# A change to a kernel

A Trainium2 kernel in raw Bass for eight cores. Each change is traced through the code before it is run; then its result is given, and at the end why.

## The inputs

From the reference program:

~~~python
D_MODEL = 2048
BATCH = 2
SEQ = 8192
DEPTH = 1
MIX_WIDTH = D_MODEL
HEAD_DIM = 128
POOL_WINDOWS = (2, 4, 8, 16)
N_POOL_GROUPS = len(POOL_WINDOWS)
POOL_WIDTH = MIX_WIDTH // 4
POOL_GROUP_DIM = POOL_WIDTH // N_POOL_GROUPS
ATTN_WIDTH = MIX_WIDTH - POOL_WIDTH
N_ATTN_HEADS = ATTN_WIDTH // HEAD_DIM
DILATION_PAIRS = ((128, 1), (512, 4), (2048, 16))
N_DIL_GROUPS = len(DILATION_PAIRS)
HEADS_PER_GROUP = N_ATTN_HEADS // N_DIL_GROUPS
BLOCK = 128
D_FF = ((8 * D_MODEL // 3 + 255) // 256) * 256
D_PLE = 256
NUM_BUCKETS = 32
MAX_EXACT = NUM_BUCKETS // 2
MAX_DISTANCE = 2048
EPS = 1e-6
NEG_INF = -1e30
IN_PROJ_WIDTH = POOL_WIDTH + 3 * ATTN_WIDTH
kernel_name = "hymba_pool_dilated_attn_swiglu_ple"
def setup_inputs(seed: int = 0) -> dict:
    key = jax.random.key(seed)
    ks = jax.random.split(key, 16)
    f32 = jnp.float32
    nrm = lambda k, shape, fan_in: jax.random.normal(k, shape, f32) * (fan_in ** -0.5)
    gain = lambda k, shape: 1.0 + 0.05 * jax.random.normal(k, shape, f32)
    return {
        "x": jax.random.normal(ks[0], (BATCH, SEQ, D_MODEL), f32),
        "p": jax.random.normal(ks[1], (DEPTH, BATCH, SEQ, D_PLE), f32),
        "rel_bias": 0.5 * jax.random.normal(ks[2], (NUM_BUCKETS, N_ATTN_HEADS), f32),
        "norm_mix_g": gain(ks[3], (DEPTH, D_MODEL)),
        "w_in": nrm(ks[4], (DEPTH, D_MODEL, IN_PROJ_WIDTH), D_MODEL),
        "pool_w": nrm(ks[5], (DEPTH, N_POOL_GROUPS, POOL_GROUP_DIM, POOL_GROUP_DIM), POOL_GROUP_DIM),
        "pool_scale": gain(ks[6], (DEPTH, POOL_WIDTH)),
        "w_out": nrm(ks[7], (DEPTH, MIX_WIDTH, D_MODEL), MIX_WIDTH),
        "norm_ffn_g": gain(ks[8], (DEPTH, D_MODEL)),
        "w_gate": nrm(ks[9], (DEPTH, D_MODEL, D_FF), D_MODEL),
        "w_up": nrm(ks[10], (DEPTH, D_MODEL, D_FF), D_MODEL),
        "w_down": nrm(ks[11], (DEPTH, D_FF, D_MODEL), D_FF),
        "norm_ple_g": gain(ks[12], (DEPTH, D_MODEL)),
        "w_ple_gate": nrm(ks[13], (DEPTH, D_MODEL, D_MODEL), D_MODEL),
        "w_ple_proj": nrm(ks[14], (DEPTH, D_PLE, D_MODEL), D_PLE),
        "final_norm_g": gain(ks[15], (D_MODEL,)),
    }
~~~

## The kernel

This version passes the check below. Parts that the changes do not touch are left out, as marked.

~~~python
import numpy as np
from contextlib import ExitStack
import concourse.bass as bass
import concourse.mybir as mybir
from concourse.bass_utils import run_bass_kernel_spmd
F32 = mybir.dt.float32
BF16 = mybir.dt.bfloat16
AF = mybir.ActivationFunctionType
ALU = mybir.AluOpType
NT = 2048
D = 2048
KC = 16
DFF = 5632
TT = 1024
EPS = 1e-6
QSCALE = float(128 ** -0.5)
NEG = -1e30
GD = (1, 4, 16)
NB = TT // 128
PARTS = ((0, 12), (12, 12), (24, 12), (36, 8))
G_FFN, G_PLE, G_FIN, G_MIX = range(4)
REGION = (1, 2, 3, 1, 0, 1, 2, 3)
RING3 = (0, 3, 2, 1)
OUT_K = tuple(k for k in range(1, 16) if k not in (7, 11, 15)) + (7, 11, 15, 0)
def gate_order():
    units = [(2 * ap + e, b) for ap in range(2) for b in range(NB) for e in range(2)]
    order = []
    for n in range(len(units) + 2):
        if n < len(units):
            order.append(("pg",) + units[n])
        if n >= 2:
            order.append(("pp",) + units[n - 2])
    return order
GATES = gate_order()
class Signal:
    def __init__(self, nc, stack, name, counts):
        self.sem = stack.enter_context(nc.semaphore(name))
        self.value = 0
        self.at = counts.setdefault(name, {})
        self.counted = "end" in self.at
    def tick(self, event, by=1):
        self.value += by
        self.at[event] = self.value
        self.at["end"] = self.value
        return by
    def when(self, event="end"):
        return self.at[event] if self.counted else 1
# ... lines 48 to 62 left out
def head_groups(g, j):
    return [("K", g, j, c) for c in ((4, 0, 1, 2, 3) if g == 1 else range(4))] + [("Q", g, j, c) for c in range(4)]
# ... lines 65 to 77 left out
def spread(steps, slots):
    fill = {}
    for s, k in zip(steps, slots):
        fill.setdefault(k, []).append(s)
    return fill
def in_halves(steps):
    return [("H", s, part) for s in steps for part in range(2)]
# ... lines 85 to 126 left out
def blocks_of(p):
    return 2 * p, 2 * p + 1
def key_tile(g, blk):
    return 2 * blk if g == 2 else blk // 4 * 5 + blk % 4 if g == 1 else blk
def value_tiles(g, blk):
    if g == 2:
        return blk, 16 + blk
    return key_tile(g, blk), key_tile(g, blk) + 1
def value_place(g, b):
    if g == 2:
        return b, b < 16, b % 16
    if g == 1:
        return (5 * b, True, b) if b < 4 else ((b - 4) // 4 * 5 + 1 + (b - 4) % 4, False, b - 4)
    return b, b == 0, b - 1
def build(counts):
    nc = bass.Bass("TRN2", target_bir_lowering=False)
    def din(name, shape):
        return nc.dram_tensor(name, shape, F32, kind="ExternalInput").ap()
# ... lines 145 to 160 left out
    out_d = nc.dram_tensor("out", [NT, D], F32, kind="ExternalOutput").ap()
    num_d = nc.dram_tensor("num_d", [2, 4, 128, NT], F32, kind="Internal").ap()
    stat_d = nc.dram_tensor("stat_d", [4, 2, 3, NT], F32, kind="Internal").ap()
    f_d = nc.dram_tensor("f_d", [4, 9, NT], BF16, kind="Internal").ap()
    mix_d = nc.dram_tensor("mix_d", [KC, 128, NT], BF16, kind="Internal").ap()
# ... lines 166 to 168 left out
    def wview(w, r0, nk, c0, ncols):
        return w[r0:r0 + nk * 128, c0:c0 + ncols].rearrange("(k p) n -> p k n", p=128)
    with ExitStack() as st:
        def sb(stack, name, shape, dt):
            return stack.enter_context(nc.sbuf_tensor(name, shape, dt))
        def signal(name):
            return Signal(nc, st, name, counts)
# ... lines 176 to 180 left out
        bank = [st.enter_context(nc.psum_tensor(f"bank{i}", [128, 512], F32)) for i in range(8)]
# ... lines 182 to 199 left out
        V = [None] * 3
# ... lines 201 to 219 left out
        with ExitStack() as s2:
# ... lines 221 to 241 left out
            P = [sb(s2, f"P{i}", [128, 512], BF16) for i in range(2)]
            PT = [sb(s2, f"PT{i}", [128, 512], BF16) for i in range(2)]
# ... lines 244 to 286 left out
        frow_in = signal("frow_in")
        nums_in = [signal(f"nums_in{i}") for i in range(2)]
        fin_dve = signal("fin_dve")
        y_out = [signal(f"y_out{i}") for i in range(2)]
        poolw_in = signal("poolw_in")
        rcnt_in = signal("rcnt_in")
# ... lines 293 to 295 left out
        end2 = [fill, copy_act, copy_dve, *bm_in, bias_dve, exp_act, pt_dve, num_act, *num_out, stat_out, fac_in,
                fac_dve, fac_act, f_out, frow_in, *nums_in, fin_dve, *y_out, poolw_in, rcnt_in, post_dve, *mo_out]
        wpp_in = signal("wpp_in")
        mix_in = [signal(f"mix_in{p}") for p in range(NB // 2)]
# ... lines 300 to 314 left out
        order = full_order()
        steps = [s[1] if s[0] == "H" else s for s in order if s[0] != "H" or s[2] == 1]
        pair_no = {s[1:]: n for n, s in enumerate(s for s in order if s[0] == "S")}
        head_no = {(g, j): (2 - g) * 4 + j for g in range(3) for j in range(4)}
# ... lines 319 to 323 left out
        def slab_of(s):
            return ("U",) if s[0] in ("U", "UH") else ("K", 0) if s[0] == "KH" else s[:2]
        def copier(s):
            if s[0] in ("Q", "U", "UH", "KH", "MIX"):
                return copy_act
            if s[0] == "ST":
                return copy_dve
            return copy_act if s[-1] % 2 == 0 else copy_dve
# ... lines 332 to 335 left out
        def out_order(tt):
            if tt == 0:
                first = [(a, b) for a in range(2) for b in range(NB)]
            else:
                first = [(a, b) for b in range(NB) for a in range(2)]
            return first + [(a, b) for b in range(NB) for a in (2, 3)]
# ... lines 342 to 366 left out
        def freed3(key):
            if key[0] in ("out", "dn"):
                return h_dve, key
            if key[0] in ("g", "pg"):
                return gate_act, key
            return (prod_dve, key) if key[0] == "u" else (gated_dve, key)
        def unit_end(unit):
            return (prod_dve, ("u",) + unit[1:]) if unit[0] == "g" else (h_dve, unit)
        place, before, reader = {}, {}, {}
        def put(key, n, sig, event):
            place[key] = n
            before[key] = reader.get(n)
            reader[n] = (sig, event)
# ... lines 380 to 405 left out
        def bank3(key):
            return bank[place[key]]
        def query_place(g, j, c):
            buf = qb[head_no[g, j] % 2][:, :]
            if g == 2:
                return buf.rearrange("p (r i) -> p r i", r=16)[:, :, 32 * c:32 * c + 32]
            if g == 1:
                return buf.rearrange("p (r b a i) -> p r b a i", r=4, b=4, a=4)[:, :, c, :, :]
            return buf.rearrange("p (b r i) -> p b r i", b=16, r=16)[:, 4 * c:4 * c + 4, :, :]
        def query_source(g, src):
            if g == 2:
                return src.rearrange("p (i r) -> p r i", r=16)
            if g == 1:
                return src.rearrange("p (i a r) -> p r a i", a=4, r=4)
            return src.rearrange("p (b i r) -> p b r i", b=4, r=16)
        def keys_of(g, j):
            return k2[j][:, :, :, :].rearrange("p r h i -> p (r h i)") if g == 2 else kb[head_no[g, j] - 4]
        def key_place(g, j, c):
            if g == 2:
                if c < 4:
                    return k2[j][:, 4 * c:4 * c + 4, 0, :]
                return k2[j][:, :, 1, 32 * (c - 4):32 * (c - 4) + 32]
            buf = kb[head_no[g, j] - 4]
            if g == 1:
                return buf[:, :].rearrange("p (r b i) -> p r b i", r=4, b=5)[:, :, 0 if c == 4 else 1 + c, :]
            return buf[:, 128 + 512 * c:640 + 512 * c]
        def key_source(g, c, src):
            if g == 2:
                return src.rearrange("p (r i) -> p r i", r=4) if c < 4 else src.rearrange("p (i r) -> p r i", r=16)
            if g == 1:
                return src.rearrange("p (i r) -> p r i", r=4)
            return src
        def sums_place(g, j, t):
            if g == 2:
                return numq[t % 4][:, :]
            if g == 1:
                return numq[t % 4][:, :].rearrange("p (a b i) -> p a b i", a=4, b=4)
            return num0[j % 2][:, :].rearrange("p (r b i) -> p r b i", r=16, i=8)[:, :, 4 * t:4 * t + 4, :]
        def sums_source(g, src):
            if g == 2:
                return src
            if g == 1:
                return src.rearrange("p (b a i) -> p a b i", a=4, b=4)
            return src.rearrange("p (b r i) -> p r b i", b=4, r=16)
        def tensor_program():
# ... lines 451 to 453 left out
            def group(key):
                if before[key]:
                    sig, event = before[key]
                    pe.wait_ge(sig.sem, sig.when(event))
                return bank[place[key]]
            def slab(s):
                key = slab_of(s)
                if key not in seen:
                    pe.wait_ge(w_ld[slot_of[key]].sem, w_ld[slot_of[key]].when(key))
                    seen.add(key)
                return wr[slot_of[key]][:, :].rearrange("p (k n) -> p k n", k=KC)
            def copied(kind, g, j=None):
                key = (kind, g) if j is None else (kind, g, j)
                for sig in (copy_act, copy_dve):
                    if (sig,) + key in last_copy:
                        pe.wait_ge(sig.sem, sig.when(last_copy[(sig,) + key]))
            def turned_x(n):
                pe.wait_ge(xT_act.sem, xT_act.when(n))
                pe.wait_ge(xT_dve.sem, xT_dve.when(n))
            for s in order:
# ... lines 474 to 485 left out
                elif s[0] in ("K", "Q"):
# ... lines 487 to 498 left out
                    for kc in ks:
                        t = pe.matmul(bk[:, :], wv[:, kc, :], src[:, kc], start=(kc == 0), stop=(kc == KC - 1))
                    if opened is not False:
                        t.then_inc(fill.sem, fill.tick(s))
                elif s[0] == "V":
# ... lines 504 to 600 left out
            def slab3(key):
                n = slab_no[key]
                landed = w_ld[RING3[n % 4]]
                pe.wait_ge(landed.sem, landed.when(key))
                return wr[RING3[n % 4]]
            def by_token(key, src, b, wv, nk):
                bk = group(key)
                for kk in range(nk):
                    t = pe.matmul(bk[:, :], src[:, kk, :], wv[:, kk, :], start=(kk == 0), stop=(kk == nk - 1))
                t.then_inc(fill3.sem, fill3.tick(key))
# ... lines 611 to 624 left out
            def turn(kind, tt, b):
                pe.wait_ge(hb_dve.sem, hb_dve.when((kind, tt, b)))
                for half in range(2):
                    for sig, event in turned[-2:]:
                        pe.wait_ge(sig.sem, sig.when(event))
                    bv = bank[6 + half][:, :].bitcast(BF16)
                    for k in range(8):
                        c = (8 * half + k) * 128
                        t = pe.transpose(bv[:, k * 128:(k + 1) * 128], hb[b % 2][:, c:c + 128], identb[:])
                    t.then_inc(fill3.sem, fill3.tick((kind, tt, b, half)))
                turned.append((hn_act, (kind, tt, b, 1)))
# ... lines 636 to 687 left out
            def mean_of_x(n):
                c = n // 4
                if c in (3, 5, 6, 7):
                    old = {3: 0, 5: 3, 6: 1, 7: 2}[c]
                    sc.wait_ge(fill.sem, fill.when(("V", 2, 4 * old + 3)))
                    sc.wait_ge(tail_pool.sem, tail_pool.when(4 * old + 3))
                sc.wait_ge(x_in[n % 4].sem, x_in[n % 4].when(n))
                c0 = REGION[c] * 512 + n % 4 * 128
                sc.activation(xnT[:, :, c0:c0 + 128], x[n % 4][:, :].rearrange("p (k n) -> p k n", k=KC), AF.Square,
                              scale=float(D ** -0.5), accum_out=ssx[:, n:n + 1]
                              ).then_inc(mean_x.sem, mean_x.tick(n))
# ... lines 699 to 754 left out
                                  ).then_inc(fac_act.sem, fac_act.tick(j))
                elif s[0] == "UH":
                    sc.wait_ge(fill.sem, fill.when(s))
                    sc.copy(uh[:, :, :].rearrange("p c n -> p (c n)"), bank[place[s]][:, 0:64]
                            ).then_inc(copy_act.sem, copy_act.tick(s))
                elif s[0] == "KH":
                    sc.wait_ge(fill.sem, fill.when(s))
                    sc.copy(hk[:, :, :].rearrange("p j n -> p (j n)"), bank[place[s]][:, :]
                            ).then_inc(copy_act.sem, copy_act.tick(s))
                elif s[0] == "U":
                    n = pool_no[s[1:]]
                    if n >= 2:
                        sc.wait_ge(post_dve.sem, post_dve.when(pool_at[n - 2]))
                    elif n == 0:
                        sc.wait_ge(fill.sem, fill.when(("UH",)))
                    sc.wait_ge(fill.sem, fill.when(s))
                    sc.copy(u[n % 2][:, 16:528], bank[place[s]][:, :]).then_inc(copy_act.sem, copy_act.tick(s))
                elif s[0] == "MIX":
                    _, c, q = s
                    m = 1 if c == 1 else 0
                    src = bank[place[s]][:, :].rearrange("p (i r) -> p r i", r=16)
                    dst = mo[m][:, :].rearrange("p (r i) -> p r i", r=16)[:, :, 32 * q:32 * q + 32]
                    if (c, q) == (3, 0):
                        sc.wait_ge(const_sp.sem, const_sp.when())
                    if q == 0 and c in (2, 0):
                        sc.wait_ge(mo_out[0].sem, mo_out[0].when(3 if c == 2 else 2))
                    elif (c, q) == (1, 0):
                        sc.wait_ge(fill.sem, fill.when(("S", 0, 2, 7)))
                    sc.wait_ge(fill.sem, fill.when(s))
                    if c == 0:
                        if q == 0:
                            sc.wait_ge(fill.sem, fill.when(last_pv))
                        sc.activation(hnT[:, c, :].rearrange("p (r i) -> p r i", r=8)[:, :, 32 * q:32 * q + 32],
                                      src[:, 0:8, :], AF.Copy, scale=pscale[:, c:c + 1])
                        t = sc.activation(dst[:, 8:16, :], src[:, 8:16, :], AF.Copy, scale=pscale[:, c:c + 1])
                    else:
                        t = sc.activation(dst, src, AF.Copy, scale=pscale[:, c:c + 1])
                    t.then_inc(copy_act.sem, copy_act.tick(s))
            def mean(kind, n, tt, b, after):
                sc.wait_ge(h_dve.sem, h_dve.when(after))
                if kind != "F" and b < 2:
                    sc.wait_ge(fill3.sem, fill3.when(("F" if kind == "P" else "P", tt, 6 + b, 1)))
                elif kind != "Y" and b >= 2:
                    sc.wait_ge(fill3.sem, fill3.when((kind, tt, b - 2, 1)))
                if mean_act.value:
                    sc.wait_ge(mean_act.sem, mean_act.value)
                sc.activation(hb[b % 2][:], h[:, b, :], AF.Square, scale=float(D ** -0.5),
                              accum_out=ss[:, n, b:b + 1]).then_inc(mean_act.sem, mean_act.tick((kind, tt, b)))
            def copy_turned(kind, tt, b):
                for half in range(2):
                    sc.wait_ge(fill3.sem, fill3.when((kind, tt, b, half)))
                    sc.copy(hnT[:, 8 * half:8 * half + 8, b * 128:(b + 1) * 128],
                            bank[6 + half][:, :].bitcast(BF16).rearrange("p (k n) -> p k n", k=8)
                            ).then_inc(hn_act.sem, hn_act.tick((kind, tt, b, half)))
            def nonlinear(key, func):
                u = unit_no[key]
                if u >= 3:
                    sig, event = unit_end(units[u - 3])
                    sc.wait_ge(sig.sem, sig.when(event))
                sc.wait_ge(fill3.sem, fill3.when(key))
                sc.activation(sg[u % 3][:], bank3(key)[:, :], func).then_inc(gate_act.sem, gate_act.tick(key))
            for s in end2:
                sc.wait_ge(s.sem, s.when())
            for tt in range(NT // TT):
                for b in range(NB):
                    mean("F", 0, tt, b, ("out", tt, 3, b))
                    if b >= 2:
                        copy_turned("F", tt, b - 2)
                for q, (f0, nf) in enumerate(PARTS):
                    for fl in range(f0, f0 + nf):
                        for s in range(2):
                            nonlinear(("g", tt, fl, s), AF.Silu)
                            if fl == 0 and s == 0:
                                copy_turned("F", tt, 6)
                                copy_turned("F", tt, 7)
                for b in range(NB):
                    mean("P", 1, tt, b, ("dn", tt, 3, 3, b))
                    if b >= 2:
                        copy_turned("P", tt, b - 2)
                for ap in range(2):
                    for b in range(NB):
                        for e in range(2):
                            nonlinear(("pg", tt, 2 * ap + e, b), AF.Sigmoid)
                            if ap == 0 and b == 0:
                                copy_turned("P", tt, 6 + e)
                        if ap == 1 and b >= 1:
                            mean("Y", 2, tt, b - 1, ("pg", tt, 3, b - 1))
                mean("Y", 2, tt, NB - 1, ("pg", tt, 3, NB - 1))
        def vector_program():
            ve = nc.vector
            ve.memset(minus_half[:], -0.5).then_inc(const_dve.sem, const_dve.tick("all"))
            def normed_x(n):
                if n == 0:
                    ve.wait_ge(gmix_in.sem, gmix_in.when())
                else:
                    ve.wait_ge(fill.sem, fill.when(("T", n - 1, 1)))
                ve.wait_ge(root_x.sem, root_x.when(n))
                ve.scalar_tensor_tensor(out=hx[:], in0=x[n % 4][:], scalar=rsx[:, n:n + 1], in1=gmix[:],
                                        op0=ALU.mult, op1=ALU.mult).then_inc(hx_dve.sem, hx_dve.tick(n))
            normed_x(0)
            for s in steps:
                if s[0] == "T":
                    n = s[1]
                    c0 = REGION[n // 4] * 512 + n % 4 * 128
                    ve.wait_ge(fill.sem, fill.when(("T", n, 1)))
                    ve.tensor_copy(xnT[:, 8:16, c0:c0 + 128],
                                   bank[7][:, :].bitcast(BF16).rearrange("p (k n) -> p k n", k=8)
                                   ).then_inc(xT_dve.sem, xT_dve.tick(n))
                    if n + 1 < 32:
                        normed_x(n + 1)
                elif s[0] in ("K", "V") and copier(s) is copy_dve:
                    src = bank[place[s]][:, :]
                    ve.wait_ge(fill.sem, fill.when(s))
                    if s[0] == "K":
                        _, g, j, c = s
                        t = ve.tensor_copy(key_place(g, j, c), key_source(g, c, src))
                    else:
                        t = ve.tensor_copy(V[s[1]][:, value_place(s[1], s[2])[0], :], src)
                    t.then_inc(copy_dve.sem, copy_dve.tick(s))
                elif s[0] == "S":
                    _, g, j, p = s
                    n = pair_no[s[1:]]
                    m = head_no[g, j]
                    if p == 0:
                        ve.wait_ge(bm_in[m % 2].sem, bm_in[m % 2].when(m))
                    ve.wait_ge(fill.sem, fill.when(s))
                    some = bm[m % 2][:, :, :]
                    if g == 2 or p % (2 if g == 1 else 8):
                        v = 0 if g == 2 else 1
                        some = bm[m % 2][:, v:v + 1, :].broadcast_to((128, 2, 256))
                    bk = bank[place[s]][:, :].rearrange("p (e n) -> p e n", e=2)
                    ve.tensor_tensor(out=bk, in0=bk, in1=some, op=ALU.add
                                     ).then_inc(bias_dve.sem, bias_dve.tick(("sum", n)))
                    ve.wait_ge(bias_dve.sem, bias_dve.when(("sum", n)))
                    t = ve.tensor_reduce(out=stat[m % 2][:, 2 * p:2 * p + 2], in_=bk, axis=mybir.AxisListType.X,
                                         op=ALU.max, negate=True)
                    t.then_inc(bias_dve.sem, bias_dve.tick(n))
                elif s[0] == "X":
                    n = pair_no[s[1:]]
                    if n >= 2:
                        ve.wait_ge(fill.sem, fill.when(("PV",) + [k for k in pair_no if pair_no[k] == n - 2][0]))
                    ve.wait_ge(fill.sem, fill.when(s))
                    ve.tensor_copy(PT[n % 2][:, :], bank[place[s]][:, :].bitcast(BF16)[:, 0:512]
                                   ).then_inc(pt_dve.sem, pt_dve.tick(n))
                elif s[0] == "ST":
                    m = head_no[s[1:]]
                    if m:
                        ve.wait_ge(stat_out.sem, stat_out.when((2 - (m - 1) // 4, (m - 1) % 4, 1)))
                    ve.wait_ge(fill.sem, fill.when(s))
                    ve.tensor_copy(stT[:, :], bank[place[s]][0:32, 0:128]).then_inc(copy_dve.sem, copy_dve.tick(s))
                elif s[0] == "FAC":
                    j = s[1]
                    def step(name):
                        return fac_dve.tick((j, name))
                    def done(name):
                        ve.wait_ge(fac_dve.sem, fac_dve.when((j, name)))
                    neg, den, lo = cal[:, 0, :, :], cal[:, 1, :, :], low[:, :]
                    ve.wait_ge(fac_in.sem, fac_in.when(j))
                    ve.tensor_tensor(out=lo, in0=neg[:, 0, :], in1=neg[:, 1, :], op=ALU.min
                                     ).then_inc(fac_dve.sem, step("min2"))
                    done("min2")
                    ve.tensor_tensor(out=lo, in0=lo, in1=neg[:, 2, :], op=ALU.min
                                     ).then_inc(fac_dve.sem, step("min3"))
                    done("min3")
                    for g in range(3):
                        t = ve.tensor_tensor(out=neg[:, g, :], in0=lo, in1=neg[:, g, :], op=ALU.subtract)
                    t.then_inc(fac_dve.sem, step("diff"))
                    ve.wait_ge(fac_act.sem, fac_act.when(j))
                    ve.tensor_tensor(out=den, in0=den, in1=neg, op=ALU.mult).then_inc(fac_dve.sem, step("den"))
                    done("den")
                    ve.tensor_tensor(out=lo, in0=den[:, 0, :], in1=den[:, 1, :], op=ALU.add
                                     ).then_inc(fac_dve.sem, step("sum2"))
                    done("sum2")
                    ve.tensor_tensor(out=lo, in0=lo, in1=den[:, 2, :], op=ALU.add
                                     ).then_inc(fac_dve.sem, step("sum3"))
                    done("sum3")
                    ve.reciprocal(lo, lo).then_inc(fac_dve.sem, step("one over"))
                    done("one over")
                    for g in range(3):
                        t = ve.tensor_tensor(out=neg[:, g, :], in0=neg[:, g, :], in1=lo, op=ALU.mult)
                    t.then_inc(fac_dve.sem, step("factor"))
                    done("factor")
                    if j:
                        ve.wait_ge(f_out.sem, f_out.when(j - 1))
                    ve.tensor_copy(split[:, 0:3, :], neg).then_inc(fac_dve.sem, step("high"))
                    done("high")
                    ve.tensor_tensor(out=neg, in0=neg, in1=split[:, 0:3, :], op=ALU.subtract
                                     ).then_inc(fac_dve.sem, step("rest"))
                    done("rest")
                    ve.tensor_copy(split[:, 3:6, :], neg).then_inc(fac_dve.sem, step("middle"))
                    done("middle")
                    ve.tensor_tensor(out=neg, in0=neg, in1=split[:, 3:6, :], op=ALU.subtract
                                     ).then_inc(fac_dve.sem, step("rest2"))
                    done("rest2")
                    ve.tensor_copy(split[:, 6:9, :], neg).then_inc(fac_dve.sem, step("end"))
                elif s[0] == "FB":
                    _, j, q, g = s
                    direct = j == 3 and q < 2
                    if g == 0:
                        ve.wait_ge(num_act.sem, num_act.when((0, j, 3)))
                        ve.wait_ge(nums_in[q % 2].sem, nums_in[q % 2].when((j, q)))
                        if direct and q == 0:
                            ve.wait_ge(fill.sem, fill.when(last_pv))
                    src = nums[q % 2][:, g - 1, :] if g else num0[j % 2][:, q * 512:(q + 1) * 512]
                    if direct:
                        to = hnT[:, 7 + 4 * g, q * 512:(q + 1) * 512]
                    else:
                        to = ys[q % 2][:, g - 1, :] if g else y0[q % 2][:, :]
                    ve.wait_ge(fill.sem, fill.when(s))
                    ve.tensor_tensor(out=to, in0=src, in1=bank[place[s]][:, :], op=ALU.mult
                                     ).then_inc(fin_dve.sem, fin_dve.tick((j, q, g)))
                elif s[0] == "POST":
                    _, c, q = s
                    n = pool_no[c, q]
                    w = 2 << c
                    cur, dst = u[n % 2][:, :], pooled[n % 2]
                    def step(name):
                        return post_dve.tick((c, q, name))
                    def done(name):
                        ve.wait_ge(post_dve.sem, post_dve.when((c, q, name)))
                    if n >= 2:
                        ve.wait_ge(fill.sem, fill.when(("MIX",) + pool_at[n - 2]))
                    ve.wait_ge(copy_act.sem, copy_act.when(("U", c, q)))
                    if q == 0:
                        ve.tensor_copy(cur[:, 0:16], uh[:, c, :]).then_inc(post_dve.sem, step("halo"))
                        done("halo")
                    else:
                        ve.wait_ge(post_dve.sem, post_dve.when((c, q - 1)))
                    for stp in range(c + 1):
                        sh = 1 << stp
                        c0 = 16 - w + 2 * sh
                        to = pw[stp % 2]
                        ve.tensor_tensor(out=to[:, c0:528], in0=cur[:, c0:528], in1=cur[:, c0 - sh:528 - sh],
                                         op=ALU.add).then_inc(post_dve.sem, step(stp))
                        done(stp)
                        cur = to[:, :]
                    t = ve.scalar_tensor_tensor(out=dst[:, :], in0=cur[:, 16:528], scalar=1.0 / w,
                                                in1=u[n % 2][:, 16:528], op0=ALU.mult, op1=ALU.subtract)
                    if q == 0:
                        t.then_inc(post_dve.sem, step("mean"))
                        if n == 0:
                            ve.wait_ge(rcnt_in.sem, rcnt_in.when())
                        ve.tensor_tensor(out=t16[:], in0=cur[:, 16:32], in1=rcnt[:, c, :], op=ALU.mult
                                         ).then_inc(post_dve.sem, step("t16"))
                        done("t16")
                        t = ve.tensor_tensor(out=dst[:, 0:16], in0=t16[:], in1=u[n % 2][:, 16:32], op=ALU.subtract)
                    if q < 3:
                        t = ve.tensor_copy(u[(n + 1) % 2][:, 0:16], u[n % 2][:, 512:528])
                    t.then_inc(post_dve.sem, post_dve.tick((c, q)))
                if s == ("V", 0, 16):
                    ve.wait_ge(fill.sem, fill.when(s))
                    ve.memset(frow[:, :], 0.0).then_inc(frow_dve.sem, frow_dve.tick("all"))
            def add(key, a, b):
                hv = h[:, b, a * 512:(a + 1) * 512]
                ve.wait_ge(fill3.sem, fill3.when(key))
                ve.tensor_tensor(out=hv, in0=bank3(key)[:, :], in1=hv, op=ALU.add
                                 ).then_inc(h_dve.sem, h_dve.tick(key))
            def normed(kind, n, tt, b):
                if b == 0:
                    ve.wait_ge(g_in.sem, g_in.when((kind, tt)))
                ve.wait_ge(root_pool.sem, root_pool.when((kind, tt, b)))
                ve.scalar_tensor_tensor(out=hb[b % 2][:], in0=h[:, b, :], scalar=rs[:, n, b:b + 1], in1=gbc[:],
                                        op0=ALU.mult, op1=ALU.mult).then_inc(hb_dve.sem, hb_dve.tick((kind, tt, b)))
            def output(tt, b):
                if b == 0:
                    ve.wait_ge(g_in.sem, g_in.when(("Y", tt)))
                ve.wait_ge(root_pool.sem, root_pool.when(("Y", tt, b)))
                ve.scalar_tensor_tensor(out=h[:, b, :], in0=h[:, b, :], scalar=rs[:, 2, b:b + 1], in1=gbc[:],
                                        op0=ALU.mult, op1=ALU.mult).then_inc(y_dve.sem, y_dve.tick((tt, b)))
            for tt in range(NT // TT):
                for a, b in out_order(tt):
                    if tt == 0 and b == 0:
                        ve.wait_ge(h0_in[a].sem, h0_in[a].when())
                    elif tt and a == 0:
                        ve.wait_ge(h_in[b].sem, h_in[b].when(tt))
                    add(("out", tt, a, b), a, b)
                    if a == 3 and b >= 1:
                        normed("F", 0, tt, b - 1)
                normed("F", 0, tt, NB - 1)
                for q, (f0, nf) in enumerate(PARTS):
                    for fl in range(f0, f0 + nf):
                        for s in range(2):
                            kg, ku = ("g", tt, fl, s), ("u", tt, fl, s)
                            ve.wait_ge(fill3.sem, fill3.when(ku))
                            ve.wait_ge(gate_act.sem, gate_act.when(kg))
                            ve.tensor_tensor(out=actv[:, fl - f0, s * 512:(s + 1) * 512], in0=sg[unit_no[kg] % 3][:],
                                             in1=bank3(ku)[:, :], op=ALU.mult
                                             ).then_inc(prod_dve.sem, prod_dve.tick(ku))
                    ve.wait_ge(h_dve.sem, h_dve.value)
                    for ap in range(2):
                        for b in range(NB):
                            for a in (2 * ap, 2 * ap + 1):
                                add(("dn", tt, q, a, b), a, b)
                            if q == 3 and ap == 1 and b >= 1:
                                normed("P", 1, tt, b - 1)
                normed("P", 1, tt, NB - 1)
                for ap in range(2):
                    for b in range(NB):
                        for a in (2 * ap, 2 * ap + 1):
                            kg, kp = ("pg", tt, a, b), ("pp", tt, a, b)
                            t = sg[unit_no[kg] % 3]
                            hv = h[:, b, a * 512:(a + 1) * 512]
                            ve.wait_ge(gate_act.sem, gate_act.when(kg))
                            ve.wait_ge(fill3.sem, fill3.when(kp))
                            ve.tensor_tensor(out=t[:], in0=t[:], in1=bank3(kp)[:, :], op=ALU.mult
                                             ).then_inc(gated_dve.sem, gated_dve.tick(kp))
                            ve.wait_ge(gated_dve.sem, gated_dve.when(kp))
                            ve.tensor_tensor(out=hv, in0=t[:], in1=hv, op=ALU.add
                                             ).then_inc(h_dve.sem, h_dve.tick(kg))
                        if ap == 1 and b >= 2:
                            output(tt, b - 2)
                output(tt, NB - 2)
                output(tt, NB - 1)
        def pool_program():
            po = nc.gpsimd
            def load_in(key, *waits):
                for sig, event in waits:
                    po.wait_ge(sig.sem, sig.when(event))
                c0 = 0 if key == ("U",) else 512 * (1 + "QKV".index(key[0]) * 3 + key[1])
                landed = w_ld[slot_of[key]]
                po.dma_start(out=wr[slot_of[key]][:, :].rearrange("p (k n) -> p k n", k=KC),
                             in_=wview(w_in, 0, KC, c0, 512)).then_inc(landed.sem, landed.tick(key, 16))
            po.dma_start(out=identb[:], in_=ident_d).then_inc(const_pool.sem, const_pool.tick("i", 16))
            load_in(("V", 2))
            load_in(("K", 2))
            po.wait_ge(const_dve.sem, const_dve.when())
            def tail(n):
                c0 = REGION[n // 4] * 512 + n % 4 * 128
                po.wait_ge(xT_act.sem, xT_act.when(n))
                po.wait_ge(xT_dve.sem, xT_dve.when(n))
                po.tensor_copy(xnH[:, :, n:512:16], xnT[:, :, c0 + 96:c0 + 128]
                               ).then_inc(tail_pool.sem, tail_pool.tick(n))
            for n in range(32):
                po.wait_ge(mean_x.sem, mean_x.when(n))
                po.tensor_scalar(vax[:, n:n + 1], ssx[:, n:n + 1], EPS, None, ALU.add
                                 ).then_inc(root_x.sem, root_x.tick(("+", n)))
                po.wait_ge(root_x.sem, root_x.when(("+", n)))
                po.tensor_tensor(out=rsx[:, n:n + 1], in0=vax[:, n:n + 1], in1=minus_half[:], op=ALU.pow
                                 ).then_inc(root_x.sem, root_x.tick(n))
                if 3 <= n < 19:
                    tail(n - 3)
            po.wait_ge(const_pool.sem, const_pool.when("i"))
            po.dma_start(out=sel[:], in_=sel_d).then_inc(const_pool.sem, const_pool.tick("s", 16))
            load_in(("Q", 2), (fill, ("K", 2, 3, 7)))
            load_in(("K", 1), (fill, ("V", 2, 31)))
            load_in(("Q", 1), (fill, ("S", 2, 1, 7)))
            load_in(("V", 1), (fill, ("Q", 2, 3, 3)))
            load_in(("K", 0), (fill, ("S", 2, 3, 7)))
            load_in(("Q", 0), (fill, ("V", 1, 19)))
            load_in(("V", 0), (fill, ("K", 1, 3, 3)))
            load_in(("U",), (fill, ("Q", 1, 3, 3)))
            po.wait_ge(fill.sem, fill.when(("UH",)))
            po.dma_start(out=poolw[:], in_=poolw_d).then_inc(poolw_in.sem, poolw_in.tick("all", 16))
            def load_wpp(tt, half):
                po.dma_start(out=wpp[half], in_=wview(w_pp, 0, 2, half * TT, TT)
                             ).then_inc(wpp_in.sem, wpp_in.tick((tt, half), 16))
            def load_h0(a):
                po.dma_start(out=h[:, :, a * 512:(a + 1) * 512], in_=x_own[:, 0:NB, a * 512:(a + 1) * 512]
                             ).then_inc(h0_in[a].sem, h0_in[a].tick("all", 16))
            def roots(kind, n, tt):
                for b in range(NB):
                    po.wait_ge(mean_act.sem, mean_act.when((kind, tt, b)))
                    po.tensor_scalar(va[:, n, b:b + 1], ss[:, n, b:b + 1], EPS, None, ALU.add
                                     ).then_inc(root_pool.sem, root_pool.tick(("+", kind, tt, b)))
                    po.wait_ge(root_pool.sem, root_pool.when(("+", kind, tt, b)))
                    po.tensor_tensor(out=rs[:, n, b:b + 1], in0=va[:, n, b:b + 1], in1=minus_half[:], op=ALU.pow
                                     ).then_inc(root_pool.sem, root_pool.tick((kind, tt, b)))
            for n, key in enumerate(slabs):
                slot = RING3[n % 4]
                if key == ("g", key[1], 1):
                    roots("F", 0, key[1])
                elif key == ("pg", key[1], 2):
                    roots("P", 1, key[1])
                elif key == ("out", 1, 2):
                    roots("Y", 2, 0)
                if n == 0:
                    po.wait_ge(fill.sem, fill.when(("Q", 0, 3, 3)))
                elif n == 1:
                    po.wait_ge(fill.sem, fill.when(("K", 0, 3, 3)))
                elif n == 2:
                    po.wait_ge(fill.sem, fill.when(("U", 0, 3)))
                    load_h0(0)
                    load_h0(1)
                elif n == 3:
                    load_h0(2)
                    load_h0(3)
                    po.wait_ge(fin_dve.sem, fin_dve.when((3, 3, 2)))
                    for o in y_out:
                        po.wait_ge(o.sem, o.when())
                else:
                    po.wait_ge(fill3.sem, fill3.when(slab_last[slabs[n - 4]]))
                landed, tt = w_ld[slot], key[1]
                if key[0] == "out":
                    src, nk = wview(w_out, 0, KC, key[2] * 512, 512), KC
                elif key[0] == "g":
                    src, nk = wview(w_gate, 0, KC, key[2] * 512, 512), KC
                elif key[0] == "u":
                    src, nk = wview(w_up, 0, KC, key[2] * 512, 512), KC
                elif key[0] == "dn":
                    f0, nk = PARTS[key[2]]
                    src = wview(w_down, f0 * 128, nk, key[3] * 512, 512)
                else:
                    src, nk = wview(w_pg, 0, KC, key[2] * 512, 512), KC
                if key == ("dn", tt, 3, 1):
# ... lines 1159 to 1171 left out
        def sync_program():
            sy = nc.sync
            def load_x(n):
                if n >= 4:
                    sy.wait_ge(hx_dve.sem, hx_dve.when(n - 4))
                src = x_halo[:, n, :] if n < 16 else xh[n * 128:(n + 1) * 128, :]
                sy.dma_start(out=x[n % 4][:], in_=src).then_inc(x_in[n % 4].sem, x_in[n % 4].tick(n, 16))
# ... lines 1179 to 1187 left out
            def load_bm(m):
                g, j = heads[m]
                if m < 2:
                    sy.wait_ge(fill.sem, fill.when(("T", 31, 1)))
                else:
                    sy.wait_ge(bias_dve.sem, bias_dve.when(pair_no[heads[m - 2] + (7,)]))
                sy.dma_start(out=bm[m % 2][:], in_=bias_d[g, j]).then_inc(bm_in[m % 2].sem, bm_in[m % 2].tick(m, 16))
            def load_sums(j, q):
                if (j, q) == (0, 0):
                    sy.wait_ge(fill.sem, fill.when(("V", 0, 16)))
                    for o in num_out:
                        sy.wait_ge(o.sem, o.when())
                prev = (j, q - 2) if q >= 2 else (j - 1, q + 2)
                if prev[0] == 3:
                    sy.wait_ge(fin_dve.sem, fin_dve.when((3, prev[1], 2)))
                elif prev[0] >= 0:
                    sy.wait_ge(y_out[q % 2].sem, y_out[q % 2].when(prev))
                sy.dma_start(out=nums[q % 2][:], in_=num_d[:, j, :, q * 512:(q + 1) * 512].rearrange("g p n -> p g n")
                             ).then_inc(nums_in[q % 2].sem, nums_in[q % 2].tick((j, q), 16))
            def store_stat(g, j):
                for e in range(2):
                    to, src = stat_d[j, e, g], stT[16 * e:16 * e + 16, :]
                    if g == 2:
                        to = to.rearrange("(t i) -> t i", t=16)
                    elif g == 1:
                        to = to.rearrange("(a t i) -> t a i", a=4, t=16)
                        src = src.rearrange("t (a i) -> t a i", a=4)
                    else:
                        to = to.rearrange("(r t i) -> t r i", r=16, t=16)
                        src = src.rearrange("t (r i) -> t r i", r=16)
                    sy.dma_start(out=to, in_=src).then_inc(stat_out.sem, stat_out.tick((g, j, e), 16))
            load_bm(0)
            load_bm(1)
            for s in steps:
# ... lines 1222 to 1246 left out
                elif s[0] == "FAC":
                    j = s[1]
                    if j == 3:
                        sy.wait_ge(fill.sem, fill.when(last_pv))
                        sy.wait_ge(fin_dve.sem, fin_dve.when((2, 3, 2)))
                        for q in (2, 3):
                            sy.wait_ge(y_out[q % 2].sem, y_out[q % 2].when((2, q)))
                        for g in range(3):
                            k = 4 + 4 * g
# ... lines 1256 to 1266 left out
                elif s[0] == "FB" and s[3] == 0:
                    _, j, q, g = s
                    if (j, q) not in ((0, 0), (3, 3)):
                        load_sums(*((j, q + 1) if q < 3 else (j + 1, 0)))
                elif s[0] == "FB" and s[3] == 2:
                    _, j, q, g = s
                    if j < 3 or q >= 2:
                        sy.wait_ge(fin_dve.sem, fin_dve.when((j, q, 2)))
                        for to, src in ((mix_d[4 + j, :, q * 512:(q + 1) * 512], y0[q % 2][:, :]),
                                        (mix_d[8:16].rearrange("(g j) p n -> j p g n", j=4)[j, :, :, q * 512:(q + 1) * 512],
                                         ys[q % 2])):
                            sy.dma_start(out=to, in_=src).then_inc(y_out[q % 2].sem, y_out[q % 2].tick((j, q), 16))
                elif s == ("UH",):
                    sy.wait_ge(fill.sem, fill.when(s))
# ... lines 1281 to 1295 left out
            def load_h(tt, b):
                sy.dma_start(out=h[:, b, :], in_=x_own[:, tt * NB + b, :]).then_inc(h_in[b].sem, h_in[b].tick(tt, 16))
            def load_mix(tt, pair):
                c0 = tt * TT + pair * 256
                sy.wait_ge(fill3.sem, fill3.when(("pg", tt - 1, 3, 2 * pair + 1)))
                sy.dma_start(out=hnT[:, :, pair * 256:(pair + 1) * 256],
                             in_=mix_d[:, :, c0:c0 + 256].rearrange("k p n -> p k n")
                             ).then_inc(mix_in[pair].sem, mix_in[pair].tick(tt, 16))
            def load_gain(n, event):
                sy.dma_start(out=gbc[:], in_=gbc_d[n]).then_inc(g_in.sem, g_in.tick(event, 16))
# ... lines 1306 to 1333 left out
def _bucket(n):
    n = np.asarray(n, dtype=np.int32)
    nf = np.maximum(n, 1).astype(np.float32)
    large = 16 + (np.log(nf / np.float32(16)) / np.float32(np.log(2048 / 16)) * np.float32(16)).astype(np.int32)
    large = np.minimum(large, 31)
    return np.where(n < 16, n, large)
def _positions(g):
    p = np.arange(128)
    if g == 2:
        return p
    return 4 * (p % 32) + p // 32 if g == 1 else 16 * (p % 8) + p // 8
# ... lines 1345 to 1391 left out
_NC_CACHE = {}
def _get_nc():
    if "nc" not in _NC_CACHE:
        counts = {}
        build(counts)
        _NC_CACHE["nc"] = build(counts)
    return _NC_CACHE["nc"]
def kernel(**inputs):
    maps = _host_inputs(inputs)
    nc = _get_nc()
    res = run_bass_kernel_spmd(nc, maps, core_ids=list(range(8)))
    out = np.zeros((2, 4 * NT, D), np.float32)
    for c in range(8):
        b, qd = c // 4, c % 4
        out[b, qd * NT:(qd + 1) * NT] = np.asarray(res.results[c]["out"], dtype=np.float32)
    return out
~~~

## The check

Each version is built for the chip and then run in the instruction-level simulator with its race detector on. The run must end, and the outputs must be finite and agree with the reference within bounds. A version can fail by a data race, a semaphore race, a deadlock, NaN or inf, wrong values, a read of memory that it has not written, or a refusal by the build. The simulator fills memory that was never written with NaN and refuses most reads of bytes that still belong to an earlier tile.

## Change 1, to the kernel above

~~~diff
--- before.py
+++ after.py
@@ -952,9 +952,10 @@
                     direct = j == 3 and q < 2
                     if g == 0:
                         ve.wait_ge(num_act.sem, num_act.when((0, j, 3)))
-                        ve.wait_ge(nums_in[q % 2].sem, nums_in[q % 2].when((j, q)))
                         if direct and q == 0:
                             ve.wait_ge(fill.sem, fill.when(last_pv))
+                    elif g == 1:
+                        ve.wait_ge(nums_in[q % 2].sem, nums_in[q % 2].when((j, q)))
                     src = nums[q % 2][:, g - 1, :] if g else num0[j % 2][:, q * 512:(q + 1) * 512]
                     if direct:
                         to = hnT[:, 7 + 4 * g, q * 512:(q + 1) * 512]
~~~

### Trace

1. The diff has one hunk, in the "FB" branch of `vector_program`. The wait on `nums_in[q % 2]` for `(j, q)` leaves the `g == 0` arm and becomes the `elif g == 1` arm. The semaphore and value are unchanged. Among the buffers whose accesses follow the wait are `nums[q % 2]`, `y0[q % 2]`, `ys[q % 2]` and `hnT`.

2. Is every read of `nums` still covered? For g = 0, `src` is `num0[j % 2][:, q * 512:(q + 1) * 512]`, not `nums`. For g = 1 the source is `nums[q % 2][:, 0, :]` and for g = 2 it is `nums[q % 2][:, 1, :]`. The sync branches (`s[3] == 0` prefetches, `s[3] == 2` stores) fit the step order 0, 1, 2, though `full_order` is left out. On that order the wait precedes both reads on the vector queue, so the loaded data is covered. `num0` keeps `num_act.when((0, j, 3))`.

3. Can the move hang? The load for `(j, q+1)` is issued at sync's step `(j, q, 0)` and needs only `y_out` or `fin_dve` of an earlier piece. The moved wait stands later on the vector queue, where it blocks less than before. No cycle arises, and `nums_in` gets the same increments of 16.

4. What else did the removed position order? Step (j, q, 0) writes `to = ... y0[q % 2][:, :]` when not direct. `y0` has two slots, so (0, 2, 0) overwrites what (0, 0, 0) wrote. The reader of the old contents is the sync DMA `(mix_d[4 + j, :, ...], y0[q % 2][:, :])`, which increments `y_out[q % 2]`.

5. Which line made the vector engine wait for that DMA? Its FB branch has no wait on `y_out`. The chain ran through the load: `load_sums(j, q)` with q = 2 has `prev = (j, 0)` and does `sy.wait_ge(y_out[q % 2].sem, y_out[q % 2].when(prev))` before it issues the `nums` DMA. For (0, 0) the stores bring `y_out[0]` to 32, both stores, and only then is the load for (0, 2) issued. The vector engine's wait on `nums_in[0]` at (0, 2, 0) therefore implied that the store out of `y0[0]` had finished.

6. The new order by hand, j = 0. At (0, 0, 0) `y0[0]` is written, at g = 2 `ys[0]`; sync then waits `fin_dve.when((0, 0, 2))` and starts the two stores. At (0, 1, 0) `y0[1]` is written; at (0, 1, 1) the vector engine waits for `nums_in[1]` of (0, 1). That load was issued at sync's step (0, 0, 0), ahead of the stores of (0, 0), so it proves nothing about them. At (0, 2, 0) the remaining waits are `num_act.when((0, 0, 3))`, already met, and `fill.when(s)`. The write to `y0[0]` follows while the store may still be reading it.

7. Does `fill.when(s)` close it? The tensor engine's FB lines are left out. The printed `group` helper waits for the previous reader of the bank, and `frow_in` concerns the factor rows; neither is by nature a completion of `y_out`. The Trainium skill's DMA page says a transfer's data is known complete only from its full completion semaphore, with most of about 2 µs as receipt latency, so issuing the store early proves nothing.

8. Could other vector waits between pieces carry the order? `bm_in` at p == 0 and `stat_out` at "ST" come from sync, but each occurs once per head, while four pieces reuse two slots. They might cover a particular reuse; nothing printed places one between every store and its overwrite, (0, 2), (0, 3), (1, 0) onwards. The interleaving in `full_order` is unseen.

9. Remaining places. `ys[q % 2]` is written at g = 1 and 2, after the moved wait, so it keeps its protection. For j = 3 and q < 2 the target is `hnT`, guarded by `last_pv` on its first trip. For (3, 2) and (3, 3) the previous `y0` use is (2, 2) and (2, 3), whose `y_out` sync awaits at FAC 3.

10. Weighing: the reads of `nums` stay safe, but the g = 0 write into `y0[q % 2]` lost its only printed order against the store of the piece two earlier. The forecast is a data race on `y0` between a vector write and a DMA read; wrong values in `mix_d` would be secondary.

Verdict before the run: it fails with a data race (chance of passing: 7 in 100).

### Result

The version failed with a data race.

~~~text
RaceCondition: Single-core race (core 0)
WRITE(y0_0) without proper synchronization with prior op READ(y0_0) that updates y_out0 to 16, but this WRITE only waited on y_out0 >= 0. The prior op is SDMA packets on HWDGE queue of SP (qSPDynamicHW) engines 0,1,2,3,4,5,6,7,8,9,10,11,12,13,14,15 (#103 on engine 0).
Prior Instruction I-24827 :  SP DMACopy out=[dt.bfloat16@mix_d_set+1048576:[[2048, 128], [1, 512]]] in=[dt.bfloat16@y0_0_set:[[512, 128], [1, 512]]] queue=qSPDynamicHW mode=Copy oob_is_err=True cce_op=AluOpType.bypass single_packet=False ant_dge_precooked=True  update:S[y_out0]+=16
Current Instruction I-22000 : DVE TensorTensor out=[dt.bfloat16@y0_0_set:[[512, 128], [1, 512]]] in=[dt.float32@num0_set+1024:[[2048, 128], [1, 512]], dt.float32@bank2_set:[[512, 128], [1, 512]]] op=AluOpType.mult  update:S[fin_dve]++1
~~~

## Trying a fix

Steps 4 to 6 found this fault: the current write, q = 2 by `num0_set+1024`, meets the prior store of (0, 0), whose increment takes `y_out0` to 16. Two stores make 32. The g = 0 arm must wait for the earlier piece's stores itself.

~~~diff
--- before.py
+++ after.py
@@ -953,4 +953,7 @@
                     if g == 0:
                         ve.wait_ge(num_act.sem, num_act.when((0, j, 3)))
+                        prev = (j, q - 2) if q >= 2 else (j - 1, q + 2)
+                        if 0 <= prev[0] < 3:
+                            ve.wait_ge(y_out[q % 2].sem, y_out[q % 2].when(prev))
                         if direct and q == 0:
                             ve.wait_ge(fill.sem, fill.when(last_pv))
~~~

Each g = 0 write now waits for both stores of the slot's last use. For (3, 2) and (3, 3) the waits at (3, 0) and (3, 1) already cover (2, 2) and (2, 3). The next increment of the same semaphore follows the new wait, so its count is safe. The stores need only earlier vector work, so a deadlock is unlikely. A left-out alias that relied on the load itself is the remaining, small risk. Chance of passing: 94 in 100.

The patched version passed the check.

The run confirms that the added wait closes the race on `y0`; the patched version was not run on a chip. It cures the fault with slightly more order than needed: the waits at (3, 0) and (3, 1) precede `hnT` writes, and `load_sums` with the g = 1 wait already supplies that order later. "The stores need only earlier vector work" is false: `load_sums(0, 0)` first waits for `fill` and `num_out` on sync's queue. The move of `nums_in` stays.

## Why change 1 failed

The rule is that of the Trainium skill's DMA page: only the full completion count shows that a transfer is done, so a compute engine that rewrites a buffer it reads should be ordered after that count, directly or through a chain of waits.

Before the change, `load_sums` waited for `y_out` ahead of the load, and the vector engine waited for that load ahead of its g = 0 write.

On a chip the overwrite could reach `mix_d` if the store is late; nothing printed bounds its finish, so harm is possible, not run.

The trace in hindsight. The forecast was right, and steps 4 and 5 decided it, with step 6's conclusion. Step 6 is false on one point, and step 3 for the same load: the printed condition `(j, q) not in ((0, 0), (3, 3))` skips sync's step (0, 0, 0), so the load for (0, 1) must be issued in lines that are left out. For it `prev` is (-1, 3), so `load_sums` waits for no `y_out`, and step 6's conclusion that this load proves nothing about the stores of (0, 0) stands. Step 7 left the tensor engine's FB lines open and step 8 the order from `full_order`; the message settles that neither orders the reported pair. Later reuses, (0, 3) and (1, 0) onwards, are not shown by the failing run. Step 2 rests on the unseen order of g, which the results do not contradict. Step 9's claim that `ys` keeps its protection follows from the code, but the patched version does not test it, because its new wait at g = 0 also precedes the `ys` writes. For (3, 2) and (3, 3), sync's wait at FAC 3 does not by itself hold the vector engine; the g = 1 waits for the loads of (3, 0) and (3, 1) do, since `load_sums` waits for (2, 2) and (2, 3) before them.

To carry over. When a wait on a load is moved past a write, list what the loading queue itself waited for before issuing that load; the wait may have been the only order for another buffer's reuse, as `nums_in` was for `y0`.
